# A change to a kernel

A Trainium2 kernel in raw Bass. Each change is traced through the code before it is run; then its result is given, and at the end why.

## The inputs

From the reference program:

~~~python
D_MODEL = 1024
BATCH = 1
SEQ = 512
DEPTH = 2
N_EVEN = (DEPTH + 1) // 2
N_ODD = DEPTH // 2
NORM_EPS = 1e-6
D_FF = 4 * D_MODEL
LRU_WIDTH = D_MODEL // 2
LRU_BLOCKS = 8
LRU_BLOCK = LRU_WIDTH // LRU_BLOCKS
CONV_WIDTH = 4
LRU_C = 8.0
RWKV_WIDTH = D_MODEL // 2
RWKV_HEAD = 64
RWKV_HEADS = RWKV_WIDTH // RWKV_HEAD
DECAY_LORA = 64
AAA_LORA = 64
GATE_LORA = 128
RWKV_LN_EPS = 64e-5
RWKV_COLS = 3 * RWKV_WIDTH + DECAY_LORA + AAA_LORA + GATE_LORA
AB_IN = 2 * LRU_WIDTH + RWKV_COLS
RET_HEADS = 4
RET_QK = D_MODEL
RET_V = 2 * D_MODEL
RET_DK = RET_QK // RET_HEADS
RET_DV = RET_V // RET_HEADS
RET_CHUNK = 128
RET_EPS = 1e-6
ROPE_BASE = 10000.0
RET_IN = 2 * RET_QK + 2 * RET_V
kernel_name = "hybrid_rglru_rwkv7_retention_trunk"
~~~

The reference program's inputs, by name, type and shape:

~~~text
x: float32 [1, 512, 1024]
norm_mix_pre: float32 [2, 1024]
norm_mix_post: float32 [2, 1024]
norm_ffn_pre: float32 [2, 1024]
norm_ffn_post: float32 [2, 1024]
ffn_w_in: float32 [2, 1024, 4096]
ffn_w_out: float32 [2, 4096, 1024]
ab_w_in: float32 [1, 1024, 2816]
ab_w_out: float32 [1, 1024, 1024]
lru_conv_w: float32 [1, 4, 512]
lru_conv_b: float32 [1, 512]
lru_wa: float32 [1, 8, 64, 64]
lru_ba: float32 [1, 512]
lru_wx: float32 [1, 8, 64, 64]
lru_bx: float32 [1, 512]
lru_lambda: float32 [1, 512]
rwkv_mu: float32 [1, 1792]
rwkv_w0: float32 [1, 512]
rwkv_w2: float32 [1, 64, 512]
rwkv_a0: float32 [1, 512]
rwkv_a2: float32 [1, 64, 512]
rwkv_g2: float32 [1, 128, 512]
rwkv_k_k: float32 [1, 512]
rwkv_k_a: float32 [1, 512]
rwkv_r_k: float32 [1, 512]
rwkv_ln_w: float32 [1, 512]
rwkv_ln_b: float32 [1, 512]
ret_w_in: float32 [1, 1024, 6144]
ret_w_out: float32 [1, 2048, 1024]
~~~

## The kernel

This version passes the check below. Parts that the changes do not touch are left out, as marked.

~~~python
from contextlib import ExitStack
import numpy as np
import concourse.bass as bass
from concourse import mybir
F32 = mybir.dt.float32
F32R = mybir.dt.float32r
ALU = mybir.AluOpType
ACT = mybir.ActivationFunctionType
P = 128
D = 1024
T = 512
KT = D // P
TT = T // P
FF = 4 * D
# ... lines 15 to 27 left out
def in_chunk(pair):
    return 4 * pair if pair else 1
def out_chunk(pair):
    return 7 + 4 * pair if pair + 1 < PAIRS else 16
AG_CHUNKS = [in_chunk(pair) + 2 for pair in range(PAIRS)]
# ... lines 33 to 106 left out
class Count:
# ... lines 108 to 112 left out
    def now(self, b):
        return self.n[b]
def trunk_kernel(nc, x, weights, pairs, vectors, const, ret_const, last_gain, out):
    with ExitStack() as ctx:
# ... lines 117 to 119 left out
        def S(name):
            name = SERIES_OF.get(name, (name,))[0]
            if name not in sems:
                sems[name] = ctx.enter_context(nc.semaphore(name))
            return sems[name]
# ... lines 125 to 132 left out
        fT = nc.alloc_sbuf_tensor_at("fT", [P, TT, D], F32, offset=f_at)
# ... lines 134 to 174 left out
        yH, yL = ([ab(f"{n}{i}", [2, T], F32R) for i in range(2)] for n in ("yH", "yL"))
# ... lines 176 to 186 left out
        S_low, gain_row = ffn("S_low", [4, 4, HALF], F32R), ffn("gain_row", D)
# ... lines 188 to 193 left out
        S_both = nc.alloc_sbuf_tensor_at("S_both", [P, 4, HALF], F32, offset=ffn.at - 4 * D)
        uT = nc.alloc_sbuf_tensor_at("uT", [P, TT, D], F32, offset=start)
# ... lines 196 to 249 left out
        def pv(q, pair):
            return pp[pair % 2][:, q:q + 1]
# ... lines 252 to 315 left out
        def chunk_ready(pe, c):
            pe.wait_ge(S("w_lo"), c + 1)
        def wtile(c, row, col, width):
            o = row * width + col
            return WH[c % RING][:, o:o + P], WL[c % RING][:, o:o + P]
        def columns(c, j, rows=KT, width=2 * P):
            return [wtile(c, k, j * P, width) for k in range(rows)]
        def units(pe, use, banks, ws, xs, left=0, tile_ready=None, part=None):
            for b in banks if part is None or part[0] == 0 else ():
                n = use.next(b)
                if n > 1:
                    pe.wait_ge(S(f"acc_free{b}"), n - 1)
            for k, (xh, xl) in enumerate(xs):
                if part is not None and not part[0] <= k < part[1]:
                    continue
                if tile_ready:
                    tile_ready(k)
                for b, w in zip(banks, ws):
                    wh, wl = w[k]
                    first = k == (part[0] if part else 0) and b == banks[0]
                    mm = pe.matmul(bank[b][:], wh, xh, start=(k == 0), stop=False)
                    if first and left > 0:
                        mm.then_inc(S("chunk_left"), 1)
                    mm = pe.matmul(bank[b][:], wh, xl, start=False, stop=False)
                    if first and left > 1:
                        mm.then_inc(S("chunk_left"), 1)
                    mm = pe.matmul(bank[b][:], wl, xh, start=False, stop=(k == len(xs) - 1))
                    if k == len(xs) - 1:
                        mm.then_inc(S(f"acc_full{b}"), 1)
# ... lines 345 to 395 left out
        def post_norm_pe(pe, use, m):
            chunk_ready(pe, NEXT[m])
# ... lines 398 to 411 left out
        def first_products(pe, use, m, banks, c):
            chunk_ready(pe, c + 1)
# ... lines 414 to 437 left out
        def x_tiles(pe, m):
            def tile_ready(kt):
                pe.wait_ge(S("x_hi"), x_count(m, kt))
                pe.wait_ge(S("x_lo"), x_count(m, kt))
            return tile_ready
# ... lines 443 to 445 left out
        def post_root_act(act, m):
            act.wait_ge(S("post_sums"), m + 1)
            if m == 1:
                nc.scalar.activation(post_root, bank[4][:, 0:TT], ACT.Sqrt, scale=1.0 / D).then_inc(S("post_root"), 1)
            else:
                nc.scalar.activation(post_root, bank[4][:, 0:TT], ACT.Sqrt, bias=epsc[:, 0:1],
                                     scale=1.0 / D).then_inc(S("post_root"), 1)
# ... lines 453 to 479 left out
        def mlp_floor_act(act, m, layer):
            act.wait_ge(S("pre_sums"), m + 1)
            act.wait_ge(S("eps"), 4)
            to = MLP_SCALE ** 2 * (EPS if layer else EPS * D) ** 0.5
            nc.scalar.activation(pre_root, bank[7][:, 0:TT], ACT.Square, bias=epsc[:, 3 + layer:4 + layer],
                                 scale=to / D).then_inc(S("pre_root"), 1)
        def pre_tiles_act(act, use, m, layer, kind, c):
# ... lines 487 to 491 left out
            for i, kt in enumerate(ORDER):
                h_is_ready(act, m - 1, i)
                if kt == 0:
                    act.wait_ge(S(f"acc_full{done}"), use.now(done))
# ... lines 496 to 500 left out
        def pre_root_act(act, m):
            act.wait_ge(S("pre_sums"), m + 1)
            nc.scalar.activation(pre_root, bank[4][:, 0:TT], ACT.Sqrt, bias=epsc[:, 0:1],
                                 scale=1.0 / D).then_inc(S("pre_root"), 1)
# ... lines 505 to 566 left out
        def combine(dve, use, m):
            for b in range(2):
                term = TERM_BANKS[m][b]
                dve.wait_ge(S(f"acc_free{term}"), use.now(term))
                dve.wait_ge(S(f"acc_full{b}"), use.now(b) + 1)
                nc.vector.tensor_tensor(bank[b][:], bank[b][:], terms[:, b, :], ALU.add).then_inc(S("combined"), 1)
        def add_to_f(dve, use, b, m, first):
            n = use.next(b)
            dve.wait_ge(S(f"acc_full{b}"), n)
            if first:
                nc.vector.tensor_copy(f[:, m, :], bank[b][:]).then_inc(S(f"acc_free{b}"), 1)
            else:
                nc.vector.tensor_tensor(f[:, m, :], f[:, m, :], bank[b][:], ALU.add).then_inc(S(f"acc_free{b}"), 1)
# ... lines 580 to 590 left out
        def out_by_token_pe(pe, use, c, done):
            for n, banks in enumerate(TOKEN_BANKS):
# ... lines 593 to 596 left out
                for half in range(2):
                    cj = c + 4 + 2 * n + half
                    chunk_ready(pe, cj)
# ... lines 600 to 613 left out
        def out_by_token_act(act, use, c, q):
            for n, banks in enumerate(TOKEN_BANKS):
                split_hi(act, c + 6 + 2 * n)
                for t, b in enumerate(banks):
                    u = use.next(b)
                    if q == QUARTERS - 1:
# ... lines 620 to 624 left out
                        if n:
                            act.wait_ge(S("token_sum"), t + 1)
                            act.wait_ge(S("pre_root"), PAIRS)
                            nc.scalar.activation(post_root[:, t:t + 1], squares[:, 2, t:t + 1], ACT.Sqrt,
                                                 bias=pre_root[:, t:t + 1], scale=1.0 / D).then_inc(S("token_root"), 1)
                    if t == 1:
                        split_hi(act, c + 7 + 2 * n)
        def out_by_token_dve(dve, use, c, q):
            def part(x, t, n):
                return x[:, t, n * T:(n + 1) * T]
            def stored(t, n, ks=((0, 4),)):
                dve.wait_ge(S("token_rstd"), t + 1)
                dve.wait_ge(S("token_term"), n * TT + t + 1)
                for k0, k1 in ks:
                    u, at = part(uT, t, n).rearrange("p (k c) -> p k c", c=P)[:, k0:k1, :], hT[t][:, 4 * n + k0:4 * n + k1, :]
                    nc.vector.scalar_tensor_tensor(at, u, post_rstd[:, t:t + 1], at, ALU.mult, ALU.add).then_inc(S("out_ready"), 1)
            for n, banks in enumerate(TOKEN_BANKS):
                split_lo(dve, c + 6 + 2 * n)
                for t, b in enumerate(banks):
                    u = use.next(b)
                    dve.wait_ge(S(f"acc_full{b}"), u)
                    if q == 0:
                        nc.vector.tensor_copy(part(fT, t, n), bank[b][:]).then_inc(S(f"acc_free{b}"), 1)
                    else:
                        nc.vector.tensor_tensor(part(fT, t, n), part(fT, t, n), bank[b][:],
                                                ALU.add).then_inc(S(f"acc_free{b}"), 1)
                    if q == QUARTERS - 1:
                        dve.wait_ge(S("gain_loaded"), 16)
                        dve.wait_ge(S(f"acc_free{b}"), u)
                        nc.vector.tensor_tensor(part(uT, t, n), part(fT, t, n), gain_row[:, n * T:(n + 1) * T],
# ... lines 655 to 683 left out
        def seven_pe(pe, use, c, q, done):
            for i, banks in enumerate(SEVEN_BANKS):
                ci = c + 4 + i
                chunk_ready(pe, ci)
# ... lines 688 to 706 left out
        def seven_by_feature_pe(pe, use, c, q, done):
            for i, banks in enumerate(SEVEN_BANKS):
                ci = c + 4 + i
                chunk_ready(pe, ci)
                for n, b in enumerate(banks):
# ... lines 712 to 714 left out
                    for o in range(2):
                        to, j = bank[b][:, o * HALF:(o + 1) * HALF], 2 * n + o
                        for k, (xh, xl) in enumerate(blocks_of(slice(0, HALF))[i]):
                            if j == 0:
                                block_ready(pe, i, k, q, done)
                            wh, wl = wtile(ci, k, j * P, T)
# ... lines 721 to 814 left out
        def ffn_pe(pe, use, c0, m, layer):
            for q in range(QUARTERS):
# ... lines 817 to 820 left out
                for j in range(0, 8 if layer or q < SEVEN else 16, 2):
# ... lines 822 to 827 left out
                    if q == 0 and j == 4:
                        pe.wait_ge(S("half_lo"), HALVES[m, 2])
                        units(pe, use, [ffn_bank(q, j)], [columns(cj, 0)], X, 2, part=(0, 4))
                        chunk_ready(pe, cj)
                        units(pe, use, [ffn_bank(q, j)], [columns(cj, 0)], X, 0, part=(4, KT))
                        units(pe, use, [ffn_bank(q, j + 1)], [columns(cj, 1)], X)
                        continue
                    chunk_ready(pe, cj)
                    for k in range(2):
                        units(pe, use, [ffn_bank(q, j + k)], [columns(cj, k)], X if j < 8 else A, 1 - k,
# ... lines 838 to 840 left out
                        if layer and q == 1 and j < 4 and k:
                            for t in (j, j + 1):
                                if t >= 2:
                                    pe.wait_ge(S("h_by_token"), 2 * t - 2)
                                else:
                                    for b in (4 + 2 * t, 5 + 2 * t):
                                        pe.wait_ge(S(f"acc_free{b}"), use.now(b))
# ... lines 848 to 907 left out
        def ffn_dve(dve, use, c0, m, layer):
            for q in range(QUARTERS):
# ... lines 910 to 916 left out
                for j in range(8 if layer or seven else 16):
# ... lines 918 to 947 left out
                    else:
                        for tokens in range(2):
                            after_added(dve, layer, tokens, (j - 8) // 4, (j - 8) % 4 // 2)
                        add_to_f(dve, use, b, j - 8, q == 0)
# ... lines 952 to 967 left out
        def in_bank(name, pair):
            if pair == 0 and name in ("k", "r"):
                return 2 if name == "k" else 7
            return 1 if name in ("r", "v") else 0
        def in_unit(pe, use, name, pair, part=(0, KT)):
            k, half = UNITS[name]
            c = in_chunk(pair) + k
            new = name in ("k", "ax", "ag")
            if new and part[0] == 0 and c != 1:
                chunk_ready(pe, c)
            units(pe, use, [in_bank(name, pair)], [columns(c, half, KT, P if name == "ag" else 2 * P)], X,
                  1 if new and part[0] == 0 and (name != "k" or pair == 0) else 0, part=part)
        def in_evac(dve, use, name, pair):
            b = in_bank(name, pair)
            n = use.next(b)
            dve.wait_ge(S(f"acc_full{b}"), n)
            if pair:
                dve.wait_ge(*nth({"r": "r_mixed", "k": "k_mixed", "v": "v_mixed", "ax": "lru_in",
                                  "ag": "ya_ready"}[name], pair))
# ... lines 987 to 1005 left out
                rows, cols = ROWS[j], slice((2 * i + par) * C, (2 * i + par + 1) * C)
                mm = pe.matmul(two_sums(pr, j, par, i), lhsT[rows, cols], rhs[rows, :, cols], start=True, stop=True)
            mm.then_inc(S(signal), 1)
        def two_turned(pe, pr, lhsT, rhs, signal):
            for i, par, j in CH:
                rows, cols = ROWS[j], square(par, i)
                mm = pe.matmul(two_sums(pr, j, par, i), lhsT[rows, cols], rhs[rows, :, cols], start=True, stop=True)
            mm.then_inc(S(signal), 1)
        def by_token(pe, b, vector, signal):
            for i in range(NCH // 2):
                mm = pe.transpose(bank[b][:, i * P:(i + 1) * P], vector[:, i * P:(i + 1) * P], eye)
            mm.then_inc(S(signal), 1)
        def centred_by_token(pe, b, vector, signal):
            for i in range(NCH // 2):
                mm = pe.matmul(bank[b][:, i * P:(i + 1) * P], vector[:, i * P:(i + 1) * P], centre, start=True, stop=True)
            mm.then_inc(S(signal), 1)
        def vectors_to_n(pe, b, lhsT, rhs, signal):
            for i, par, j in CH:
                rows, cols = ROWS[j], slice((2 * i + par) * C, (2 * i + par + 1) * C)
                mm = pe.matmul(bank[b][rows, square(par, i)], lhsT[rows, cols], rhs[rows, cols], start=True, stop=True)
            mm.then_inc(S(signal), 1)
        def turned(pe, pr, lhsT, rhs, signal):
            for i, par, j in CH:
                rows, cols = ROWS[j], square(par, i)
                mm = pe.matmul(bank[2 * pr + j][ROWS[par], i * C:(i + 1) * C], lhsT[rows, cols], rhs[rows, cols],
                               start=True, stop=True)
            mm.then_inc(S(signal), 1)
        def kept(pe, b, lhsT, rhs, signal):
            for i, par, j in CH:
                rows, cols = ROWS[j], square(par, i)
                mm = pe.matmul(bank[b][rows, cols], lhsT[rows, cols], rhs[rows, cols], start=True, stop=True)
            mm.then_inc(S(signal), 1)
        def of_twin(pr, w=0):
            return twin[pr][:].rearrange("p (b x) -> p b x", b=2)[:, :, w * T // 2:(w + 1) * T // 2]
        def halves(t):
            return t[:].rearrange("p (b x) -> p b x", b=2)
        def blocks_of_twin(pr, w=0):
            return twin[pr][:].rearrange("p (b x t) -> p b x t", b=2, t=C)[:, :, w * NCH // 2:(w + 1) * NCH // 2, :]
        def blocks(t):
            return t[:].rearrange("p (b i t) -> p b i t", b=2, t=C)
        def by_parity(t):
            return t[:].rearrange("p (i b t) -> p b i t", b=2, t=C)
        def table4(k):
            return cst[:, k:k + C][:, None, None, :].to_broadcast([P, 2, NCH // 2, C])
        def head_sums(pe, b, src, signal):
            for t in range(TT):
                mm = pe.matmul(bank[b][:, 2 * t:2 * t + 2], src[:, t * P:(t + 1) * P], head1,
                               start=(t == 0), stop=(t == TT - 1), skip_group_check=True)
            mm.then_inc(S(signal), 1)
        def head_spread(pe, b, src, signal):
            for t in range(TT):
                for j, rows in enumerate(ROWS):
                    mm = pe.matmul(bank[b][rows, t * P:(t + 1) * P],
                                   src[:, 2 * t + j:2 * t + j + 1].to_broadcast([P, C]), eye,
                                   start=True, stop=True)
# ... lines 1061 to 1067 stand in the diff
            return ready
        def out_units(pe, use, pair, ms=range(KT)):
            c = out_chunk(pair)
            if 0 in ms:
                chunk_ready(pe, c)
            y = pair % 2
            ws = [[wtile(c, k, m * P, D) for k in range(2)] for m in range(KT)]
            ys = [(yH[y][:, k, :], yL[y][:, k, :]) for k in range(2)]
            if pair == LAST:
                units(pe, use, [out_bank(m, pair) for m in range(4)], ws[:4], ys, 1, y_tile(pe, pair))
            for m in ms:
                if pair < LAST or m >= 4:
                    units(pe, use, [out_bank(m, pair)], [ws[m]], ys, 1 if m == 0 and pair < LAST - 1 else 0,
                          y_tile(pe, pair) if m == 0 else None)
        def front_pe(pe, use, p):
            def need(*names):
                for name in names:
                    pe.wait_ge(*nth(name, p + 1))
            def was(*names):
                for name in names:
                    pe.wait_ge(*nth(name, p))
            def low_ranks():
                w = pp[p % 2]
                pe.wait_ge(S(f"pp_loaded{p % 2}"), 16 * (p // 2) + 16)
                pe.matmul(bank[3][:], w[0:C, P_W2A2:P_W2A2 + P], lora[0:C, :], start=True, stop=True).then_inc(S("lin_w"), 1)
                pe.matmul(bank[4][:], w[C:P, P_W2A2:P_W2A2 + P], lora[C:P, :], start=True, stop=True).then_inc(S("lin_a"), 1)
            if p == PAIRS:
                out_units(pe, use, LAST - 1, (0, 1, 2))
                was("yc_sq", "ys")
                head_sums(pe, 6, ARK, "y_var")
# ... lines 1098 to 1104 stand in the diff
            if p == 0:
                pe.wait_ge(S("half_lo"), 2)
                in_unit(pe, use, "k", 0, (0, 4))
                chunk_ready(pe, 1)
                in_unit(pe, use, "k", 0, (4, KT))
                in_unit(pe, use, "r", 0, (0, 4))
                pe.wait_ge(S("lora_ready"), 1)
                low_ranks()
                in_unit(pe, use, "r", 0, (4, KT))
                need("kk_sq")
                head_sums(pe, 6, W[7], "kk_sum")
                in_unit(pe, use, "ax", 0, (0, 3))
                need("kk_inv")
                head_spread(pe, 5, kkinv, "kk_spread")
                in_unit(pe, use, "ax", 0, (3, KT))
            else:
                low_ranks()
                in_unit(pe, use, "k", p, (0, 3))
                was("yc_sq", "ys")
                head_sums(pe, 6, ARK, "y_var")
                in_unit(pe, use, "k", p, (3, KT))
                was("ln_inv")
                head_spread(pe, 7, lninv, "ln_spread")
            if p:
                in_unit(pe, use, "r", p, (0, 4))
                need("kk_sq")
                head_sums(pe, 6, W[7], "kk_sum")
                in_unit(pe, use, "r", p, (4, KT))
                need("kk_inv")
                head_spread(pe, 5, kkinv, "kk_spread")
                in_unit(pe, use, "ax", p)
            need("rk_ready")
            if p:
                was("yn")
            pe.matmul(bank[7][:], heads, W[3][:], start=True, stop=True).then_inc(S("rk_sum"), 1)
            pe.wait_ge(S("lora_ready"), 2)
            pe.matmul(bank[2][:], pp[p % 2][:, P_G2:P_G2 + P], gate_in[:], start=True, stop=True).then_inc(S("lin_g"), 1)
            in_unit(pe, use, "v", p)
            need("lru_in", "decay_rate", "iclr")
            pe.wait_ge(S("gate_blocks"), 4 * p + 4)
            pe.matmul(bank[3][:], BDa[:], lax[:], start=True, stop=True).then_inc(S("gate_r"), 1)
            pe.matmul(bank[4][:], BDx[:], lax[:], start=True, stop=True).then_inc(S("gate_i"), 1)
            in_unit(pe, use, "ag", p)
            if p in FILLED:
                out_units(pe, use, p - 1, range(4))
        def state_place(c):
            return bank[1 + c % 3][:, c // 3 * C:(c // 3 + 1) * C]
        def chunks_pe(pe, use, p):
            def need(*names):
# ... lines 1154 to 1159 stand in the diff
                          [(yH[y][:, i, :], yL[y][:, i, :]) for i in range(2)], part=(k, k + 1))
            need("z_ready", "b_ready", "kk_spread", "bonus")
            vectors_to_t(pe, 3, W[5], W[6], "azb", 0 if p in FILLED else 1)
            need("lru_i", "rd_ready")
            two_vectors_to_t(pe, 2, W[6], z_r, "azb_t")
            pe.wait_ge(S("acc_free1"), use.now(1))
            vectors_to_n(pe, 1, W[6], W[5], "azb_n")
            between(0)
            need("nn", "nt", "g_out", "lru_r")
            turned(pe, 1, W[0], W[1], "m2")
            need("o")
            turned(pe, 3, W[1], W[0], "m2_t")
            need("nt_n")
            by_token(pe, 1, W[5], "z_turned")
            between(1)
            need("m2_s", "m2_ts")
            turned(pe, 1, W[10], W[9], "m4")
            need("e1")
            two_turned(pe, 3, W[9], unit_squared, "e2")
            need("arb")
            two_vectors_to_t(pe, 2, W[7], z_r, "azk_t")
            need("m4_s", "m4_ts", "m4_i")
            turned(pe, 1, W[0], W[11], "m8")
            need("e2_s")
            turned(pe, 3, W[1], W[10], "e4")
            need("z_by_token")
            centred_by_token(pe, 1, W[2], "v_turned")
            between(2)
            need("m8_i", "e4_s")
            turned(pe, 1, W[9], W[5], "e8")
            need("azk", "v_by_token")
            kept(pe, 1, W[8], Vt, "x2")
            need("dt_s")
            turned(pe, 3, W[2], O, "po")
            turned(pe, 1, O, W[2], "po_t")
            need("x2_s", "ark")
            two_turned(pe, 2, W[2], z_x, "yz")
            by_token(pe, 1, W[7], "k_turned")
            between(3)
            need("po_s", "po_ts")
            kept(pe, 6, W[0], W[1], "po2")
            need("yz_s", "ipt")
            kept(pe, 7, W[4], W[10], "t1z")
            need("yx_s")
            kept(pe, 2, W[4], W[11], "t1x")
            need("k_by_token")
            by_token(pe, 1, W[6], "b_turned")
            between(4)
            need("t1z_s", "ip2")
            turned(pe, 2, W[8], W[0], "w1")
            need("t1x_s")
            turned(pe, 3, W[8], W[1], "w2")
            between(5)
            need("w1_s", "b_by_token")
            turned(pe, 1, W[7], Bt, "gg")
# ... lines 1215 to 1264 left out
        def front_act(act, use, p):
# ... lines 1266 to 1304 left out
            if p:
                was("yb_ready")
                nc.scalar.activation(yH[(p - 1) % 2][:, 1, :], Zt[:], ACT.Copy).then_inc(S("yb_hi"), 1)
# ... lines 1308 to 1324 left out
        FILLED = range(1, LAST)
        def ya_high(act, p):
            act.wait_ge(*nth("ya_ready", p + 1))
            nc.scalar.activation(yH[p % 2][:, 0, :], Bt[:], ACT.Copy).then_inc(S("ya_hi"), 1)
# ... lines 1329 to 1350 left out
            evac_bank("x2", X2, 1, "x2_s")
            evac("po", W[0], 3, "po_s")
            if p not in FILLED:
                ya_high(act, p)
            evac("yz", W[10], 2, "yz_s")
            nc.scalar.activation(halves(W[11]), of_twin(2, 1), ACT.Copy).then_inc(S("yx_s"), 1)
            need("ya_lo")
            evac_tokens("k_turned", Kt, 1, "k_by_token")
            evac_bank("t1z", W[0], 7, "t1z_s")
            evac_tokens("b_turned", Bt, 1, "b_by_token")
            evac("w1", W[7], 2, "w1_s")
            if p not in FILLED:
                split_hi(act, 4 * p + 4)
            split_hi(act, 4 * p + 5)
        MIXES = {"k": (Uk, W[1], 1), "r": (Ur, W[0], 0), "v": (Uv, W[2], 2)}
        def shift_mix(dve, p, name):
            U, dst, k = MIXES[name]
            mu = V_MIX + k * PAIRS + p
            nc.vector.tensor_tensor(mixdiff[:], U[:, 0:T], U[:, 1:T + 1], ALU.subtract).then_inc(S(name + "_diff"), 1)
            dve.wait_ge(S(name + "_diff"), p + 1)
            nc.vector.scalar_tensor_tensor(dst[:], mixdiff[:], vec[:, mu:mu + 1], U[:, 1:T + 1], ALU.mult,
                                           ALU.add).then_inc(S(name + "_mixed"), 1)
        def front_dve(dve, use, p):
            def need(*names):
                for name in names:
                    dve.wait_ge(*nth(name, p + 1))
            def was(*names):
                for name in names:
                    dve.wait_ge(*nth(name, p))
            def conv():
                nc.vector.tensor_scalar(lax[:], Uax[:, 0:T], pv(Q_CW, p), pv(Q_CB, p), ALU.mult, ALU.add).then_inc(S("conv"), 1)
                for k in range(1, 4):
                    dve.wait_ge(S("conv"), 3 * p + k)
                    nc.vector.scalar_tensor_tensor(lax[:], Uax[:, k:k + T], pv(Q_CW + k, p), lax[:], ALU.mult,
                                                   ALU.add).then_inc(S("lru_in" if k == 3 else "conv"), 1)
            def normalized():
                was("ln_spread", "ys")
                nc.vector.tensor_tensor(O[:], Zt[:], bank[7][:], ALU.mult).then_inc(S("yn"), 1)
                was("yn")
                nc.vector.tensor_scalar(O[:], O[:], pv(Q_LNW, p - 1), pv(Q_LNB, p - 1), ALU.mult,
                                        ALU.add).then_inc(S("y_affine"), 1)
                was("y_affine", "bonus")
                nc.vector.tensor_tensor(O[:], O[:], bonus[:], ALU.add).then_inc(S("y_bonus"), 1)
                was("y_bonus", "g_out")
                nc.vector.tensor_tensor(Zt[:], O[:], gout[:], ALU.mult).then_inc(S("yb_ready"), 1)
            def yb_low():
                was("yb_ready", "yb_hi")
                nc.vector.tensor_tensor(yL[(p - 1) % 2][:, 1, :], Zt[:], yH[(p - 1) % 2][:, 1, :],
                                        ALU.subtract).then_inc(S("yb_lo"), 1)
            def head_inverse():
                was("ln_root")
                nc.vector.reciprocal(lninv[:], lnroot[:]).then_inc(S("ln_inv"), 1)
            def adds(*ms):
                for m in ms:
# ... lines 1405 to 1411 stand in the diff
                    if m == 3:
                        of_old_low(dve, 1)
                        normalized()
                        yb_low()
                return
            if p == 0:
                in_evac(dve, use, "k", p)
                shift_mix(dve, p, "k")
            need("decay_rate")
            nc.vector.tensor_tensor_scan(W[5][:], cst[:, K_RESET:K_RESET + T], W[3][:], 0.0, ALU.mult,
                                         ALU.add).then_inc(S("cumlog"), 1)
            need("cumlog")
            nc.vector.tensor_tensor(W[6][:], W[5][:], W[3][:], ALU.subtract).then_inc(S("cumlog_before"), 1)
            need("iclr")
            nc.vector.tensor_scalar(X2[:], W[4][:], -1.0, pv(Q_KA, p), ALU.add, ALU.mult).then_inc(S("k_factor"), 1)
            if p:
                head_inverse()
                in_evac(dve, use, "k", p)
                shift_mix(dve, p, "k")
                normalized()
            if p == 0:
                split_lo(dve, 2)
            need("kk_sum")
            nc.vector.tensor_scalar(kkm[:], bank[6][:, 0:8], 1e-24, None, ALU.max).then_inc(S("kk_floor"), 1)
            need("k_factor", "k_mixed")
            nc.vector.scalar_tensor_tensor(X2[:], X2[:], 1.0, W[1][:], ALU.add, ALU.mult).then_inc(S("k_new"), 1)
            need("k_new", "dec_inv", "kk_sum")
            nc.vector.tensor_tensor(W[7][:], X2[:], W[9][:], ALU.mult).then_inc(S("kd_ready"), 1)
            need("kk_root")
            nc.vector.reciprocal(kkinv[:], kkroot[:]).then_inc(S("kk_inv"), 1)
            if p == 1:
                split_lo(dve, 4 * p + 1)
            if p:
                split_lo(dve, 4 * p + 2)
            in_evac(dve, use, "r", p)
            shift_mix(dve, p, "r")
            need("dec", "r_mixed")
            nc.vector.tensor_tensor(Rd[:], W[0][:], W[8][:], ALU.mult).then_inc(S("rd_ready"), 1)
            need("cumlog_before")
            nc.vector.scalar_tensor_tensor(W[3][:], W[0][:], pv(Q_RK, p), X2[:], ALU.mult,
                                           ALU.mult).then_inc(S("rk_ready"), 1)
            nc.vector.tensor_copy(PC[:], chunked(W[8])[:, :, C - 1]).then_inc(S("pc_ready"), 1)
            need("kk_spread")
            nc.vector.scalar_tensor_tensor(W[11][:], W[1][:], pv(Q_KK, p), bank[5][:], ALU.mult,
                                           ALU.mult).then_inc(S("kk_ready"), 1)
            need("kk_ready", "dec_before")
            nc.vector.scalar_tensor_tensor(W[5][:], W[11][:], -1.0, W[10][:], ALU.mult,
                                           ALU.mult).then_inc(S("z_ready"), 1)
            nc.vector.tensor_tensor(mixdiff[:], W[11][:], W[4][:], ALU.mult).then_inc(S("b_plain"), 1)
            need("b_plain")
            nc.vector.tensor_tensor(W[6][:], mixdiff[:], W[9][:], ALU.mult).then_inc(S("b_ready"), 1)
            if p:
                yb_low()
            dve.wait_ge(S("blocks_zero"), 2)
            if p:
                was("gate_i")
            for dst, k in ((BDa, P_WA), (BDx, P_WX)):
                for j, rows in enumerate(ROWS):
                    nc.vector.tensor_copy(dst[rows, j * C:(j + 1) * C],
                                          pp[p % 2][rows, k:k + C]).then_inc(S("gate_blocks"), 1)
            in_evac(dve, use, "ax", p)
            conv()
            split_lo(dve, 4 * p + 3)
            in_evac(dve, use, "v", p)
            need("b_ready")
            shift_mix(dve, p, "v")
            need("rk_sum", "v_mixed")
            nc.vector.tensor_tensor(bonus[:], W[2][:], bank[7][:], ALU.mult).then_inc(S("bonus"), 1)
            need("lru_i", "lru_in")
            nc.vector.tensor_tensor(Bt[:], Bt[:], lax[:], ALU.mult).then_inc(S("lru_iu"), 1)
            in_evac(dve, use, "ag", p)
            need("lru_a", "lru_root")
            nc.vector.scalar_tensor_tensor(Kt[:], ARB[:], 1.0, Kt[:], ALU.add, ALU.mult).then_inc(S("lru_scale"), 1)
            if p in FILLED:
                adds(0)
                lru_drive(dve, p)
                adds(1)
                lru_scan(dve, p)
                adds(2)
                ya_out(dve, p)
                adds(3)
                ya_low(dve, p)
        def lru_drive(dve, p):
            dve.wait_ge(*nth("lru_scale", p + 1))
            dve.wait_ge(*nth("lru_iu", p + 1))
            nc.vector.tensor_tensor(Kt[:], Kt[:], Bt[:], ALU.mult).then_inc(S("lru_drive"), 1)
        def lru_scan(dve, p):
            dve.wait_ge(*nth("lru_drive", p + 1))
            nc.vector.tensor_tensor_scan(Bt[:], ARB[:], Kt[:], 0.0, ALU.mult, ALU.add).then_inc(S("lru_h"), 1)
        def ya_out(dve, p):
            dve.wait_ge(*nth("lru_h", p + 1))
            dve.wait_ge(*nth("gelu", p + 1))
            nc.vector.tensor_tensor(Bt[:], Bt[:], Uag[:], ALU.mult).then_inc(S("ya_ready"), 1)
        def ya_low(dve, p):
            dve.wait_ge(*nth("ya_hi", p + 1))
            nc.vector.tensor_tensor(yL[p % 2][:, 0, :], Bt[:], yH[p % 2][:, 0, :], ALU.subtract).then_inc(S("ya_lo"), 1)
        def chunks_dve(dve, use, p):
            def need(*names):
                for name in names:
                    dve.wait_ge(*nth(name, p + 1))
            def masked(dst, pr, k, name, ready, w=0):
                need(name)
                nc.vector.tensor_tensor(blocks(dst), blocks_of_twin(pr, w), table4(k), ALU.mult).then_inc(S(ready), 1)
            def unit_added(dst, pr, name, ready):
                need(name)
                nc.vector.tensor_tensor(blocks(dst), blocks_of_twin(pr), table4(K_EYE2), ALU.add).then_inc(S(ready), 1)
            def copied(dst, pr, name, ready):
                need(name)
                nc.vector.tensor_copy(halves(dst), of_twin(pr)).then_inc(S(ready), 1)
# ... lines 1521 to 1526 stand in the diff
            need("azb_n")
            nc.vector.tensor_tensor(chunked(W[4]), chunked(bank[1]), table(K_D16T), ALU.mult).then_inc(S("nt_n"), 1)
            copied(W[10], 3, "m2_t", "m2_ts")
            need("lru_iu")
            masked(lax, 2, K_LE, "azb_t", "arb", 1)
            need("m4_s")
            unit_added(W[1], 1, "m4", "m4_i")
            need("m4_ts", "nt_i", "e2")
            nc.vector.tensor_tensor(blocks(W[10]), blocks_of_twin(3), blocks(W[3]), ALU.add).then_inc(S("e2_s"), 1)
            masked(W[8], 2, K_LT, "azk_t", "azk")
            add(4)
            unit_added(W[9], 1, "m8", "m8_i")
            masked(ARK, 2, K_LE, "azk_t", "ark", 1)
            if p in FILLED:
                split_lo(dve, 4 * p + 4)
            else:
                lru_drive(dve, p)
                lru_scan(dve, p)
                ya_out(dve, p)
            copied(W[1], 1, "po_t", "po_ts")
            unit_added(W[4], 1, "po_t", "ipt")
            add(5)
            if p not in FILLED:
                ya_low(dve, p)
            need("po2")
            nc.vector.tensor_tensor(chunked(W[8]), chunked(bank[6]), table(K_EYE2), ALU.add).then_inc(S("ip2"), 1)
            need("t1x")
            nc.vector.tensor_copy(W[1][:], bank[2][:]).then_inc(S("t1x_s"), 1)
            copied(W[9], 3, "w2", "w2_s")
            unit_added(W[11], 1, "gg", "g_s")
            need("pc_ready")
            for c in range(NCH - 1):
                if c == 1:
                    need("qq", "rd_ready")
                    nc.vector.tensor_tensor(blocks(W[10]), by_parity(Rd), blocks_of_twin(2), ALU.add).then_inc(S("q_s"), 1)
                dve.wait_ge(S("state_full"), (NCH - 1) * p + c + 1)
                nc.vector.tensor_scalar(W[3][:, c * C:(c + 1) * C], state_place(c),
                                        PC[:, c:c + 1], None, ALU.mult).then_inc(S("state"), 1)
                if c == 1:
                    add(6)
            add(7)
            if p not in FILLED:
                split_lo(dve, 4 * p + 4)
            if p:
                split_lo(dve, 4 * p + 5)
        def chunks_pool(pool, p):
            pool.wait_ge(*nth("nt", p + 1))
            nc.gpsimd.tensor_tensor(chunked(W[3]), chunked(W[0]), table(K_EYE2), ALU.add).then_inc(S("nt_i"), 1)
            pool.wait_ge(*nth("nt_n", p + 1))
            nc.gpsimd.tensor_tensor(chunked(W[4]), chunked(W[4]), table(K_EYE2), ALU.add).then_inc(S("e1"), 1)
            pool.wait_ge(S("state"), (NCH - 1) * (p + 1))
            for n in range(STEPS_BEFORE[p], STEPS_BEFORE[p + 1]):
                weight_sum_step(pool, n)
        def front_pool(pool, p):
            if p and p + 1 < PAIRS:
                pool.wait_ge(*nth("y_affine", p))
                pool.dma_start(pp[(p + 1) % 2][:], pairs[p + 1]).then_inc(S(f"pp_loaded{(p + 1) % 2}"), 16)
        def mixers_ab(eng, use, front, chunks):
            for p in range(PAIRS):
                front(eng, use, p)
                chunks(eng, use, p)
            front(eng, use, PAIRS)
        def last_out_pe(pe, use):
            post_norm_pe(pe, use, 0)
        def last_out_act(act, use):
            for m in range(KT):
                square_f(act, 0, m, use, out_bank(m, LAST))
                if m in (3, 4):
                    of_f_high(act, 1, m - 3)
                if m in (5, 7):
                    one_half_hi(act, FFN0_CHUNK + 1, m // 7)
            post_root_act(act, 0)
        def last_out_dve(dve, use):
            for m in range(KT):
                add_to_f(dve, use, out_bank(m, LAST), m, False)
                if m in (4, 6, 7):
                    post_sum_dve(dve, 0, m // 2 - 2 if m < 7 else 2)
                if m in (5, 7):
                    of_f_low(dve, 1, m // 7)
            one_half_lo(dve, FFN0_CHUNK + 1, 0, HALVES[0, 1])
        def ab_uses(use):
            for j in range(2):
                use.next(j)
            for p in range(PAIRS):
                for name in UNITS:
                    use.next(in_bank(name, p))
                for m in range(KT if p else 0):
                    use.next(out_bank(m, p - 1))
        def ret_out_banks(hd):
            return [2, 3, 4, 5, 0, 1, 6, 7] if hd == RET_LAST else [2, 3, 4, 5] * 2
        def ret_pe(pe, use, m):
            for hd in range(RET_HEADS):
                n4 = 4 * hd
                c = RET_AT[hd]
                qH, kH = qkH[hd % 2]
                qL, kL = qkL[hd % 2]
                cols = [columns(c, 0), columns(c, 1), columns(c + 1, 0), columns(c + 1, 1)]
                if hd == 0:
                    first_products(pe, use, m, [0, 1, 6, 7], c)
                    for b in (2, 3):
                        pe.wait_ge(S(f"acc_free{b}"), use.now(b))
                else:
                    chunk_ready(pe, c)
                    units(pe, use, [0, 1], cols[0:2], X, 1)
                    chunk_ready(pe, c + 1)
                    pe.wait_ge(S("y_ready"), n4)
                    units(pe, use, [6], cols[2:3], X, 1)
                    units(pe, use, [7], cols[3:4], X)
                    pe.wait_ge(S("y_gated"), n4)
                    for b in (2, 3, 4, 5):
                        pe.wait_ge(S(f"acc_free{b}"), use.now(b))
                for half in range(2):
                    cv = c + 2 + half
                    ahead = hd == 0 and half == 0
                    if ahead:
                        pe.wait_ge(S("half_lo"), HALVES[m, 2])
                        pieces = [(k, (0, 1)) for k in range(4)] + [(k, (t,)) for t in (2, 3) for k in range(4)]
                    else:
                        chunk_ready(pe, cv)
                        pieces = [(k, range(TT)) for k in range(4)]
                    for k, ts in pieces:
                        kt = half * 4 + k
                        wh, wl = (w[cv % RING][:, k * T:(k + 1) * T] for w in (WH, WL))
                        if ahead and (k, ts) == (2, (0, 1)):
                            pre_sums_pe(pe, m)
                            chunk_ready(pe, cv)
                        if ahead and (k, ts) == (3, (0, 1)):
                            pre_spread_pe(pe, m)
                        if ahead and (k, ts) == (0, (2,)):
                            pe.wait_ge(S("pre_root"), m + 1)
                        if ahead and (k, ts) == (0, (3,)):
# ... lines 1658 to 1668 left out
                def gate(E):
                    cg = c + 4 + E // 2
                    if E % 2 == 0:
                        chunk_ready(pe, cg)
                    units(pe, use, [E % 2], [columns(cg, E % 2)], X, 1 if E % 2 == 0 else 0)
# ... lines 1674 to 1710 left out
                if 0 < hd < RET_LAST:
                    for j in range(KT):
                        co = c + 6 + j // 4
                        if j % 4 == 0:
                            chunk_ready(pe, co)
                        if j < 4:
                            pe.wait_ge(S("y_gated"), n4 + j + 1)
                        units(pe, use, [banks[j]], [columns(co, j % 4, 4, T)], B[(hd - 1) % 2], 1 if j % 4 == 0 else 0,
                              b_tile(hd - 1) if j == 0 else None)
                if hd == RET_LAST:
                    for half in range(2):
# ... lines 1722 to 1725 left out
                        for own in range(2):
                            chunk_ready(pe, co + own)
                            for i, j in enumerate(js):
                                if half == 0 and own == 0:
                                    pe.wait_ge(S("y_gated"), n4 + j + 1)
                                units(pe, use, [banks[j]], [ws[i]], xs, 1 if i == 0 else 0,
# ... lines 1732 to 1798 left out
        def ret_dve(dve, use, m):
# ... lines 1800 to 1806 left out
            for hd in range(RET_HEADS):
# ... lines 1808 to 1890 left out
                for j in range(KT):
                    add_to_f(dve, use, banks[j], j, hd == 1)
# ... lines 1893 to 1936 left out
        def _(pool):
# ... lines 1938 to 1940 left out
            for layer in range(2):
                to = MLP_SCALE ** 2 * (EPS if layer else EPS * D) ** 0.5
# ... lines 1943 to 1974 left out
        def _(pe):
# ... lines 1976 to 1983 left out
            units(pe, use, [0, 1], first, X, 1, x_tiles(pe, 0), (0, 4))
            chunk_ready(pe, 0)
            units(pe, use, [0, 1], first, X, 0, x_tiles(pe, 0), (4, KT))
# ... lines 1987 to 2119 left out
def tile_rows(w, rows, cols):
    part = w[rows, cols]
    k = part.shape[0] // P
    return part.reshape(k, P, part.shape[1]).transpose(1, 0, 2).reshape(P, -1)
def weight_stream(a):
# ... lines 2125 to 2127 left out
    W2 = D // 2
# ... lines 2129 to 2144 left out
    def mlp(layer):
        w1, w2 = a["ffn_w_in"][layer], a["ffn_w_out"][layer]
        for q in range(QUARTERS):
            for j in range(4):
                chunks.append(tile_rows(w1, every, s(q * D + j * 2 * P, 2 * P)))
            for j in range(4):
                if layer or q < SEVEN:
                    chunks.append(tile_rows(w2, s(q * D + j % 2 * T, T), s(j // 2 * T, T)))
                else:
                    chunks.append(tile_rows(w2, s(q * D, D), s(j * 2 * P, 2 * P)))
# ... lines 2155 to 2158 left out
    for hd in range(RET_HEADS):
        chunks.append(tile_rows(r_in, every, s(hd * 2 * P, 2 * P)))
        chunks.append(tile_rows(r_in, every, s(D + hd * 2 * P, 2 * P)))
        for half in range(2):
            chunks.append(tile_rows(r_in, s(half * D // 2, D // 2), s(2 * D + hd * T, T)))
        for half in range(2):
            chunks.append(tile_rows(r_in, every, s(4 * D + hd * T + half * 2 * P, 2 * P)))
# ... lines 2166 to 2183 left out
def vector_table(a):
    norms = np.stack([a[k] for k in ("norm_mix_pre", "norm_mix_post", "norm_ffn_pre", "norm_ffn_post")], axis=1)
    norms = norms.reshape(2 * 4 * KT, P).T
    mu = a["rwkv_mu"][0][3 * D // 2:].reshape(2, P).T
    lam = a["lru_lambda"][0].reshape(PAIRS, P).T
    mix = a["rwkv_mu"][0][:3 * D // 2].reshape(3 * PAIRS, P).T
    return np.concatenate([norms, mu, lam, mix, lam[:, 0:1]], axis=1)
def kernel(**inputs):
# ... lines 2192 to 2195 left out
    arrays = {
# ... lines 2197 to 2202 left out
        "last_gain": np.ascontiguousarray(np.broadcast_to(a["norm_ffn_post"][1][None, :], (P, D))),
# ... lines 2204 to 2206 left out
    out = nc.dram_tensor("out_tm", (T, D), F32, kind="ExternalOutput").ap()
# ... lines 2208 to 2210 left out
~~~

## The check

Each version is built for the chip and then run in the instruction-level simulator with its race detector on. The run must end, and the outputs must be finite and agree with the reference within bounds. A version can fail by a data race, a semaphore race, a deadlock, NaN or inf, wrong values, a read of memory that it has not written, or a refusal by the build. The simulator fills memory that was never written with NaN and refuses most reads of bytes that still belong to an earlier tile.

## Change 1, to the kernel above

~~~diff
--- before.py
+++ after.py
@@ -1061,7 +1061,7 @@
             mm.then_inc(S(signal), 1)
         LAST = PAIRS - 1
         def out_bank(m, pair):
-            return (2, 5, 6, 7, 4, 1, 0, 3)[m] if pair == LAST else (1, 0, 3, 4)[m % 4] if pair == LAST - 1 else (m + 1) % 2 if m < 4 else 0
+            return (2, 5, 6, 7, 4, 1, 0, 3)[m] if pair == LAST else (1, 0, 3, 4, 1, 0, 0, 0)[m] if pair == LAST - 1 else (m + 1) % 2 if m < 4 else 0
         def y_tile(pe, pair):
             def ready(k):
                 pe.wait_ge(S("yb_lo" if k else "ya_lo"), pair + 1)
@@ -1098,7 +1098,6 @@
                 out_units(pe, use, LAST - 1, (3, 4))
                 was("ln_inv")
                 head_spread(pe, 7, lninv, "ln_spread")
-                out_units(pe, use, LAST - 1, (5, 6, 7))
                 was("yn")
                 out_units(pe, use, LAST)
                 return
@@ -1154,6 +1153,13 @@
                 for name in names:
                     pe.wait_ge(*nth(name, p + 1))
             def between(n):
+                if p == LAST and n < 6:
+                    y, m, k = (p - 1) % 2, 5 + n // 2, n % 2
+                    if n == 0:
+                        chunk_ready(pe, out_chunk(p - 1))
+                    units(pe, use, [out_bank(m, p - 1)], [[wtile(out_chunk(p - 1), i, m * P, D) for i in range(2)]],
+                          [(yH[y][:, i, :], yL[y][:, i, :]) for i in range(2)],
+                          tile_ready=y_tile(pe, p - 1) if m == 5 else None, part=(k, k + 1))
                 if p in FILLED:
                     y, m, k = (p - 1) % 2, 4 + n // 2, n % 2
                     units(pe, use, [out_bank(m, p - 1)], [[wtile(out_chunk(p - 1), i, m * P, D) for i in range(2)]],
@@ -1405,7 +1411,7 @@
                     add_to_f(dve, use, out_bank(m, p - 1), m, p == 1)
             if p == PAIRS:
                 last = [out_bank(m, LAST - 1) for m in range(KT)]
-                for m in range(KT):
+                for m in range(5):
                     add_to_f(dve, use, last[m], m, False)
                     if m == 2:
                         head_inverse()
@@ -1521,6 +1527,8 @@
             def add(m):
                 if p in FILLED:
                     add_to_f(dve, use, out_bank(m, p - 1), m, p == 1)
+                if p == LAST and m < 7:
+                    add_to_f(dve, use, out_bank(m + 1, p - 1), m + 1, False)
             masked(W[1], 3, K_D16, "azb", "nn")
             masked(W[0], 2, K_D16T, "azb_t", "nt")
             masked(O, 3, K_O, "azb", "o")
~~~

### Trace

1. Hunks in order.
 - `out_bank`: pair LAST-1 changes from banks 1,0,3,4,1,0,3,4 to 1,0,3,4,1,0,0,0, so m=6 and m=7 move to bank 0.
 - `front_pe` at p == PAIRS: loses `out_units(pe, use, LAST - 1, (5, 6, 7))`.
 - `between(n)`: for p == LAST, adds half-units of m = 5,5,6,6,7,7, reading chunk `out_chunk(p - 1)` and `yH/yL[(p-1)%2]`.
 - `front_dve` at PAIRS: its loop shrinks to m = 0..4.
 - `chunks_dve.add`: at LAST adds f columns m+1 for m<7.

2. Constants. LRU_WIDTH is 512, so PAIRS = 4, LAST = 3 and FILLED = {1,2}. `out_chunk(2)` = 15 and `out_chunk(3)` = 16. The y buffer for pair 2 is index 0.

3. Is each product made and added exactly once? PE at p=3 makes m=5 (n=0,1), m=6 (n=2,3) and m=7 (n=4,5), then m=0..4 at PAIRS. On DVE the printed calls are `add(4)`, `add(5)`, `add(6)`, `add(7)`. At LAST they give f columns 5, 6, 7, and `add(7)` gives nothing because m<7 is false. The loop then adds 0..4. All eight columns are covered once.

4. Do the counts match? With part=(0,1), `units` calls `use.next(0)` and waits for `acc_free0`; with part=(1,2) it issues only k=1, whose last matmul increments `acc_full0`. PE's bank-0 order is m=5,6,7, then m=1 of pair 2, then m=6 of LAST. DVE's is the same. `ab_uses` calls `out_bank`, so the totals for ACT follow (bank 0 gets four uses, banks 3 and 4 one each). These agree.

5. Does anything in `chunks_pe` overwrite the open sum in bank 0? `turned(pe, 1)` uses banks 2,3 and `turned(pe, 3)` uses 6,7. `kept` uses 1,6,7,2, `by_token` bank 1, and `state_place` banks 1,2,3. The printed products leave bank 0 alone. A start flag clears bits only in its own bank, as the Trainium skill's PSUM page states, so the half-sum left over between(0) and between(1) survives.

6. Are the y tiles valid? m=5 passes `y_tile(pe, 2)`: k=0 waits for `ya_lo` >= 3, k=1 for `yb_lo` >= 3. Pair 2's `yb_low()` runs in `front_dve` at p=3, before the chunk section. m=6 and m=7 follow on the same PE queue. Pair 3's `ya_high` writes `yH[1]`, not `yH[0]`. No overwrite is found.

7. Is chunk 15 present and not yet released? between(0) waits for `w_lo` >= 16. DVE issues `split_lo(dve, 4 * p + 3)` = 15 in front p=3. `vectors_to_t(..., 0 if p in FILLED else 1)` signals that chunk 14 was left and precedes between(0). Chunk 15 is signalled by `units(..., ys, 1, ...)` for LAST, after m=0..4. The printed release order holds; the loader is left out.

8. Can the new waits form a circle?
 - DVE's `add(4)` needs between(1). That needs `nn`, `nt`, `o` and `nt_n`, all issued earlier on DVE, plus ACT results.
 - `add(5)` needs between(3), behind `x2_s`, `ark` and `dt_s`; ARK is written before `add(5)`. ACT's `ya_high` needs `ya_ready`, also issued before `add(5)`.
 - `add(6)` sits after state step 1, which already follows between(5) and `gg`.
 No cycle appears.

9. Next, ordering of f itself. The adds read and write `f[:, m, :]` on DVE, so each must be ordered after the previous add of that column. The Trainium skill's VectorE page says the drain does not make a same-engine read-after-write safe, though one intervening DVE op removed the staleness in its measurement. What orders pair 2's add before LAST's?
 - Columns 0..3: LAST's first unit waits for `yb_lo` >= 4, and `yb_low()` runs after the m=3 add. Covered.
 - Columns 5,6,7: added in chunks p=3 with `acc_free0`. PE's pair 2 m=1 in bank 0 waits for all three. Covered.

10. Column 4. The pair 2 add is in bank 1, the last instruction of the printed loop, after `yb_low()`, and it increments `acc_free1`. The LAST add of column 4 is in bank 4 and waits only for `acc_full4`. PE's LAST order is banks 2,5,6,7 with `y_tile`, then m=4 in bank 4. That unit waits for `acc_free4` covering the previous use of bank 4, now m=3 of pair 2, which precedes the column-4 add. `acc_free1` is first waited for by m=5 of LAST, in bank 1, one unit too late.

11. Was this covered before? Yes: pair 2's m=7 was in bank 4 and its add followed the m=4 add on DVE. LAST's m=4 unit therefore waited for a DVE increment later than the column-4 write, and DVE is strict FIFO. The move of m=7 to bank 0 removed that path.

12. Does another route close it? Between the two column-4 adds DVE issues LAST's adds for m=0..3, each waiting only for banks 2,5,6,7. `post_sum_dve` first comes after the m=4 add. `square_f` on ACT feeds nothing DVE waits for in those four steps. No printed DVE wait is met by an increment at or after pair 2's column-4 add. Four whole adds lie between, so the value would be right in time; what is missing is the semaphore path. The printed code waits in such cases even at distance, for example `need("b_ready")` before mixdiff is reused and `need("qq", "rd_ready")` before Rd is read.

13. Other places. All operands are legal: DVE reads PSUM bank 0 and SBUF f, PE writes PSUM. The removed `out_units` took only its own bank waits away; `was("yn")` stays before LAST. LAST m=7 in bank 3 waits for the m=2 add there, and its column is covered by step 9.

14. Weighing. Numbers, ring, banks and progress all hold. The one fault is the read-modify-write of `f[:, 4, :]` by two DVE instructions with no semaphore path between them, present on every schedule. The doubt is whether the detector counts two same-engine accesses four instructions apart as unordered. The forecast is a reported data race on f column 4, with a sizeable chance of a pass if queue order is accepted.

Verdict before the run: it fails with a data race (chance of passing: 39 in 100).

### Result

The version failed with a data race.

~~~text
RaceCondition: Single-core race (core 0)
READ(f) without proper synchronization with prior op WRITE(f) which is DVE instruction #375, but this READ is only synchronized with DVE instructions through #374.
Prior Instruction I-12025 : DVE TensorTensor wait:S[acc_full1]>=14 out=[dt.float32@f_set+2048:[[4096, 128], [1, 512]]] in=[dt.float32@f_set+2048:[[4096, 128], [1, 512]], dt.float32@bank0_set+512:[[1024, 128], [1, 512]]] op=AluOpType.add  update:S[acc_free1]++1
Current Instruction I-12035 : DVE TensorTensor wait:S[acc_full4]>=2 out=[dt.float32@f_set+2048:[[4096, 128], [1, 512]]] in=[dt.float32@f_set+2048:[[4096, 128], [1, 512]], dt.float32@bank4_set:[[1024, 128], [1, 512]]] op=AluOpType.add  update:S[acc_free4]++1
~~~

## Trying a fix

Step 10 found this fault: I-12025, DVE #375, is pair 2's column-4 add behind `acc_full1` >= 14; I-12035 is LAST's add, synchronized only through #374. Before I-12035, DVE must wait for I-12025's increment of `acc_free1`; waiting there leaves the bank moves intact.

~~~diff
--- before.py
+++ after.py
@@ -1607,4 +1607,6 @@
         def last_out_dve(dve, use):
             for m in range(KT):
+                if m == 4:
+                    dve.wait_ge(S("acc_free1"), use.now(1))
                 add_to_f(dve, use, out_bank(m, LAST), m, False)
                 if m in (4, 6, 7):
~~~

At m=4 DVE's count for bank 1 is 14, the use that I-12025 frees, and LAST's own bank-1 add follows at m=5. The wait therefore covers the column-4 write and depends only on earlier DVE work, so it cannot close a circle. Columns 5 to 7 are ordered by the waits in step 9. The remaining risk is a second fault in left-out code after the mixers that relied on the old bank order; a pass is likely. Chance of passing: 88 in 100.

The patched version passed the check.

The pass confirms that the wait on `acc_free1` closes the reported pair and that no further fault shows in the simulator; the patched version was not run on a chip. It cures the fault with a real semaphore path and keeps every hunk. DVE gives up only the freedom to start LAST's column-4 add before pair 2's has completed. PE's m=4 unit of LAST could hold the wait instead, which no run tested.

## Why change 1 failed

The rule, from the message, is that a read must be synchronized with the prior write even on one engine. Before the change, pair 2's m=7 add freed bank 4 after the column-4 add, so LAST's m=4 unit inherited the order. On a chip, the VectorE page measured, for the pairs of instructions it tried, that one intervening DVE op removes the staleness; LAST's adds for m=0..3 lie between, so likely only the checker objects.

The trace in hindsight. Steps 10 and 11 decided it and hold. The result settles step 14's doubt: the detector does count two DVE accesses with four adds between them as unordered. Step 7's release order rested partly on left-out lines (the loader and the body of `vectors_to_t`); the failing run does not settle it, but the patched version, which keeps those hunks, passed in the simulator.

To carry over. When an accumulator's products move to other PSUM banks, recheck for each column of the SBUF sum which semaphore orders its previous add before the next one: a later add of another column may have carried that order, by freeing the bank that the next product takes.
